# A change to a kernel

A Trainium2 kernel in Tile. Each change is traced through the code before it is run; then its result is given, and at the end why.

## The inputs

From the reference program:

~~~python
D_MODEL = 1024
BATCH = 1
SEQ = 512
DEPTH = 2
N_MIXERS = 2
HEAD_DIM = 128
N_MAIN_HEADS = 12
N_MEM_HEADS = 4
N_MEM = 256
INNER = (N_MAIN_HEADS + N_MEM_HEADS) * HEAD_DIM
MAIN_W = N_MAIN_HEADS * HEAD_DIM
MEM_W = N_MEM_HEADS * HEAD_DIM
RET_KEY_DIM = HEAD_DIM // 2
BLOCK_Q = 128
RET_CHUNK = 128
ROPE_BASE = 10000.0
EPS = 1e-6
NEG = -1e30
FOX_IN = 3 * MAIN_W + N_MAIN_HEADS + MEM_W + INNER
RET_IN = 2 * N_MAIN_HEADS * RET_KEY_DIM + MAIN_W + MEM_W + INNER
N_FOX = len(range(0, DEPTH, N_MIXERS))
N_RET = len(range(1, DEPTH, N_MIXERS))
DEPTH_2 = 1
CHUNK = 64
CONV_A_GROUPS = 8
CONV_A_GROUP_DIM = D_MODEL // 16
CONV_A_DIM = CONV_A_GROUPS * CONV_A_GROUP_DIM
CONV_A_WIDTH = 3
DN_HEADS = 4
DN_HEAD_DIM = D_MODEL // 8
DN_DIM = DN_HEADS * DN_HEAD_DIM
DN_CONV_WIDTH = 4
MIX_DIM = CONV_A_DIM + DN_DIM
IN_PROJ_DIM = 3 * CONV_A_DIM + 4 * DN_DIM + 2 * DN_HEADS
N_GROUPS = 4
EXPERTS_PER_GROUP = 8
N_EXPERTS = N_GROUPS * EXPERTS_PER_GROUP
TOP_K = 2
def setup_inputs(seed=0):
    out = dict(first_inputs(seed))
    for name, value in second_inputs(seed + 1).items():
        if name != "x":
            out[name + "_2"] = value
    return out
def setup_inputs(seed=0):
    import zlib
    import numpy as np
    out = dict(_drawn_inputs(seed))
    spreads = {}
    factors = {'mem_norm_g': 6.966}
    for name, (base, spread) in spreads.items():
        noise = np.random.default_rng([zlib.crc32(name.encode()), seed]).standard_normal(out[name].shape)
        drawn = base * np.exp(spread * noise) if base else spread * noise
        out[name] = __import__('jax').numpy.asarray(drawn.astype(out[name].dtype))
    for name, factor in factors.items():
        out[name] = (out[name] * factor).astype(out[name].dtype)
    return out
~~~

## The kernel

This version passes the check below. Parts that the changes do not touch are left out, as marked.

~~~python
import math
from contextlib import ExitStack
import numpy as np
import concourse.bass as bass
import concourse.tile as tile
from concourse import mybir
from concourse.bass import ds
F32 = mybir.dt.float32
F32R = mybir.dt.float32r
I32 = mybir.dt.int32
U32 = mybir.dt.uint32
BF16 = mybir.dt.bfloat16
# ... lines 13 to 17 left out
P = 128
S = 512
NT = S // P
D = 1024
KD = D // P
# ... lines 23 to 25 left out
MAIN = NH * P
INNER = (NH + NMH) * P
EPS = 1e-6
NE = 32
FF = 512
CAP = 64
NPAIR = NE // 2
SLOTS = NE * CAP
# ... lines 34 to 44 stand in the diff
PARTS = {2: (0, 6), 4: (6, 4), 7: (10, 6)}
SB = 32
CA = ["ident", "negpos"]
CM = ["ones", "iota", "ustrict", "eend"]
# ... lines 49 to 51 left out
LANES = S // LB
# ... lines 53 to 104 left out
class Model:
# ... lines 106 to 112 left out
    def pool(self, name, bufs=1, space=None, stack=None, side=None):
# ... lines 114 to 119 left out
    def mm(self, o, l, r, start, stop):
        self.nc.tensor.matmul(o, l, r, start=start, stop=stop)
    def tr(self, o, i):
        n = i.shape[0]
        b = i.base_partition() if callable(getattr(i, "base_partition", None)) else 0
        self.nc.tensor.transpose(o, i, self.ident[b:b + n, b:b + n])
# ... lines 126 to 128 left out
    def rsqrt(self, pool, v, tag, scale=1.0, eps=0.0, eng=None):
        V = eng or self.nc.vector
        p, n = v.shape
# ... lines 132 to 155 stand in the diff
    def piece(self, *srcs, pool=None):
        nc = self.nc
        raws, sps = self.wpools[(self.npiece % 5 % 2 if pool is None else pool) % len(self.wpools)]
        self.npiece += 1
        k = srcs[0].shape[1]
        n = srcs[0].shape[2] * len(srcs)
# ... lines 162 to 167 left out
        nc.scalar.activation(h, raw, AF.Copy)
        nc.vector.tensor_tensor(l, raw, h.bitcast(F32), op=ALU.subtract)
        return (h.rearrange("p (k n) -> p k n", k=k), l.rearrange("p (k n) -> p k n", k=k))
    def halves(self, *srcs):
        return [self.piece(*[a[:, c * 4:c * 4 + 4, :] for a in srcs]) for c in range(2)]
# ... lines 173 to 178 stand in the diff
            h = pool.tile(shape, F32R, tag=tag + "h", name=tag + "h")
            l = pool.tile(shape, F32R, tag=tag + "l", name=tag + "l")
        nc.scalar.activation(h, src, AF.Copy, scale=scale)
        if isinstance(scale, float) and scale == 1.0:
            self.last = nc.vector.tensor_tensor(l, src, h.bitcast(F32), op=ALU.subtract)
        else:
            nc.vector.scalar_tensor_tensor(out=l, in0=src, scalar=scale, in1=h.bitcast(F32),
                                           op0=ALU.mult, op1=ALU.subtract)
        return h, l
    def split1(self, pool, src, tag, shape, scale=1.0):
        h, l = (pool.tile(shape, F32R, tag=tag + n, bufs=1, name=tag + n) for n in "hl")
        return self.split_a(None, src, tag, None, scale, h, l)
# ... lines 191 to 199 left out
    def att(self):
        return self.patt.tile([P, 512], F32, tag="att", name="att")
    def trp(self):
        return self.ptr.tile([P, 512], F32, tag="att", name="trp")
    def proj_T(self, w, hs, n=S, m=P, cuts=1):
        H, L = w
        hH, hL = hs
        ps = self.acc()
# ... lines 208 to 215 left out
    def proj_few(self, pool, src, c0, m, hs, cuts=1):
        nc = self.nc
        hH, hL = hs
# ... lines 219 to 224 left out
        ps = self.acc()
# ... lines 226 to 234 left out
    def proj_tok(self, ps, w, hs, t):
        hH, hL = hs
        for k in range(KD):
            H, L = w[k // 4]
# ... lines 239 to 258 left out
        ps = self.trp()
# ... lines 260 to 262 left out
        j = self.junkp.tile([P, D], BF16, tag=self.junkt, name="junk")
        self.nc.scalar.activation(j[:, :x.shape[1]], x, AF.Square, accum_out=o)
    def gain(self, pool, row, tag="gb"):
        gb = pool.tile([P, D], F32, tag=tag, name=tag)
# ... lines 267 to 279 left out
    def norm_rows(self, x, xg, t, gb, hs):
        ss = self.sm.tile([P, 1], F32, tag="ss", name="ss")
        self.square(x, ss)
        self.nc.gpsimd.tensor_tensor(xg, x, gb, op=ALU.mult)
        self.scale_rows(xg, self.rsqrt(self.sm, ss, "rs", 1.0 / D, EPS))
        self.to_feat(xg, t, hs)
    def norm_steps(self, pool, gb, hs):
        nc = self.nc
        xg = [pool.tile([P, D], F32, tag=f"xs{t}", name="xs") for t in range(NT)]
        ss = [pool.tile([P, 2], F32, tag=f"ss{t}", name="ss") for t in range(NT)]
# ... lines 290 to 295 left out
                a = self.sm.tile([P, 1], F32, tag="ss", name="ssa")
# ... lines 297 to 299 left out
    def norm2_steps(self, pool, gf, g2, hs):
        nc = self.nc
        V, G = nc.vector, nc.gpsimd
        xg = [pool.tile([P, D], F32, tag=f"xs{t}", name="xs") for t in range(NT)]
        ss = [pool.tile([P, 2, 2], F32, tag=f"ss{t}", name="ss") for t in range(NT)]
        s1 = pool.tile([P, NT], F32, tag="s1", name="s1")
        G.tensor_tensor(g2, g2, gf, op=ALU.mult)
# ... lines 307 to 330 left out
        self.sm = self.pool("sm", 2)
# ... lines 332 to 342 left out
        self.hs = (self.hp.tile([P, KD, S], F32R, tag="hH", name="hH"),
                   self.hp.tile([P, KD, S], F32R, tag="hL", name="hL"))
        d2, dense = ExitStack(), ExitStack()
# ... lines 346 to 350 left out
        self.junkp, self.junkt = self.pool("junk", 1, stack=dense), "junk"
# ... lines 352 to 369 left out
            a = self.sm.tile([P, 1], F32, tag="ss", name="ssa")
# ... lines 371 to 401 left out
        self.rp = self.pool("rp", 1, side="right")
# ... lines 403 to 435 left out
        th = pool.tile([P, n], F32, tag=thtag, bufs=thb, name="th")
        nc.scalar.activation(th, src, AF.Tanh, scale=0.5)
# ... lines 438 to 441 left out
        t = pool.tile([P, 512], F32, tag="ot", name="ot")
# ... lines 443 to 446 left out
    def fox(self):
        nc, A = self.nc, self.A
        V, SC, G = nc.vector, nc.scalar, nc.gpsimd
# ... lines 450 to 455 left out
        ps = self.proj_few(cp, Wr[:, :, 3 * MAIN:3 * MAIN + NH], 0, NH, self.hs)
# ... lines 457 to 462 left out
        V.tensor_scalar(out=ab, in0=xf, scalar1=-1.0, scalar2=None, op0=ALU.mult)
        V.tensor_tensor(ab, ab, xf, op=ALU.max)
        SC.activation(ab, ab, AF.Exp, scale=-1.0)
        SC.activation(ab, ab, AF.Ln, bias=1.0)
        V.scalar_tensor_tensor(out=xf, in0=xf, scalar=0.0, in1=ab, op0=ALU.min, op1=ALU.subtract)
        V.tensor_tensor_scan(ab, self.ones_row(cp), xf, initial=0.0, op0=ALU.mult, op1=ALU.add)
# ... lines 469 to 472 left out
        wk = self.pool("foxw", 2, stack=st)
        heads = []
        for pr in range(8):
# ... lines 476 to 485 left out
            if pr < 6:
# ... lines 487 to 491 left out
                wv = self.halves(Wr[:, :, 2 * MAIN + c0:2 * MAIN + c0 + 256])
                v = [wk.tile([P, NT, 256], F32R, tag=n, bufs=1, name=n) for n in ("vh", "vl")]
                v3 = wk.tile([P, 256], F32, tag="v3", bufs=1, name="v3")
# ... lines 495 to 525 left out
    def fox_head(self, wk, cd, h, qT, kT, v, v3):
        nc = self.nc
        V, SC, G = nc.vector, nc.scalar, nc.gpsimd
# ... lines 529 to 570 left out
    def pair(pool, h, l, bufs=1):
# ... lines 572 to 576 left out
    def mem_head(self, wk, h, qT, pT, tags):
        nc = self.nc
        km, vm = zip(*[self.kv_views(a) for a in self.kv])
        V, SC = nc.vector, nc.scalar
# ... lines 581 to 583 left out
        for i in range(2):
# ... lines 585 to 592 left out
            for u in range(2):
                t = 2 * i + u
                SC.activation(s[:, u, :], ps[:, u * 256:(u + 1) * 256], AF.Exp, bias=nm[:, t:t + 1],
                              accum_out=rs[:, t:t + 1])
# ... lines 597 to 610 left out
    def out_proj(self, W, h0, heads, steps=None):
        nc = self.nc
        r0, nq = h0 * P, len(heads) // 2
        Wr = W[r0:r0 + len(heads) * P, :].rearrange("(k p) n -> p k n", p=P)
        def mms(ps, t, kq, w, f, e):
            H, L = w
# ... lines 617 to 622 left out
        for nh in range(2):
# ... lines 624 to 633 left out
            for t in range(NT):
                for kq in range(c, nq):
                    mms(pst[t], t, kq, w[kq], False, kq == nq - 1)
                xv = self.x[:, t, nh * 512:(nh + 1) * 512]
# ... lines 638 to 643 left out
    def out_router(self, W, heads):
        nc, A, rp = self.nc, self.A, self.rp
        V, SC = nc.vector, nc.scalar
        wr = self.rtp.tile([P, KD, 36], F32, tag="wr", name="wr")
        nc.sync.dma_start(wr[:, :, 0:4], A["router_group_w_2"][0].rearrange("(k p) n -> p k n", p=P))
        nc.sync.dma_start(wr[:, :, 4:36], A["router_expert_w_2"][0].rearrange("(k p) n -> p k n", p=P))
        V.tensor_tensor(wr, wr, self.vec["fg"][:, :, None].to_broadcast([P, KD, 36]), op=ALU.mult)
        self.gv = rp.tile([P, KD], F32, tag="gv", name="gv")
        nc.sync.dma_start(self.gv, A["ffn_norm_g_2"][0].rearrange("(n k) -> n k", k=KD))
        self.lgg = rp.tile([P, NT, 8], F32, tag="lgg", name="lgg")
        nc.gpsimd.memset(self.lgg, -3e38)
        self.lge = rp.tile([P, NT, NE], F32, tag="lge", name="lge")
        self.ss4 = rp.tile([P, NT], F32, tag="ss4", name="ss4")
# ... lines 657 to 665 stand in the diff
        self.eend = rp.tile([P, P], F32, tag="eend", name="eend")
        V.tensor_copy(self.onesb, self.const(cm, "ones"))
        V.tensor_copy(self.ustb, self.const(cm, "ustrict"))
        V.tensor_copy(self.eend, self.const(cm, "eend"))
        V.tensor_scalar(out=self.e64b, in0=self.eend[0:1, :], scalar1=float(-CAP), scalar2=None, op0=ALU.add)
        xH = rp.tile([P, NT, D], F32R, tag="xH", name="xH")
        xL = rp.tile([P, NT, D], F32R, tag="xL", name="xL")
        self.xs = (xH, xL)
        def columns(t, nh):
            ps = self.trp()
# ... lines 676 to 701 left out
            j = self.junkp.tile([P, D], BF16, tag=self.junkt, name="junk")
            SC.activation(j, self.x[:, t, :], AF.Square, accum_out=self.ss4[:, t:t + 1])
        def mms(ps, t, kq, w, f, e):
            H, L = w
# ... lines 706 to 712 left out
        for nh in range(2):
# ... lines 714 to 720 left out
            for t in range(NT):
                for kq in (2, 3):
                    mms(pst[t], t, kq, w[kq], False, kq == 3)
                xv = self.x[:, t, nh * 512:(nh + 1) * 512]
# ... lines 725 to 744 left out
    def ret(self):
        nc, A = self.nc, self.A
        V, SC, G = nc.vector, nc.scalar, nc.gpsimd
        st = ExitStack()
        wk = self.pool("retw", 1, stack=st)
# ... lines 750 to 762 left out
        KW = NH * 64
        heads = []
        for pr in range(8):
            z0 = 2 * KW + MAIN + 512 + pr * 256
            if pr < 6:
# ... lines 768 to 770 left out
                wv = self.halves(Wr[:, :, 2 * KW + pr * 256:2 * KW + pr * 256 + 256])
# ... lines 772 to 775 left out
                rot = wk.tile([P, NT, 256], F32, tag="rot", name="rot")
# ... lines 777 to 824 left out
    def ret_pair(self, wk, pr, rot, v, dT, xi, zeta, gc, hm):
        nc = self.nc
        V, SC, G = nc.vector, nc.scalar, nc.gpsimd
        kz = wk.tile([P, NT, P], F32, tag="kz", name="kz")
        for t in range(NT):
            G.tensor_tensor(kz[:, t, :].rearrange("p (j n) -> p j n", j=2),
                            rot[:, t, P:].rearrange("p (j n) -> p j n", j=2),
# ... lines 832 to 838 stand in the diff
        for j in range(2):
            q = wk.tile([P, S], F32, tag=f"qz{j}", name=f"qz{j}")
            SC.activation(q, psq, AF.Copy, scale=hm[:, j:j + 1])
            qz.append(q)
        SC.activation(kT, psk, AF.Copy)
        inn = []
        for j in range(2):
            x = wk.tile([P, NT, P], F32, tag=f"qx{j}", name=f"qx{j}")
            G.tensor_tensor(x, qz[j].rearrange("p (t n) -> p t n", t=NT),
                            xi[:, pr:pr + 1, :].to_broadcast([P, NT, P]), op=ALU.mult)
            qx.append(x)
            ps = self.att()
# ... lines 851 to 859 left out
        for c in range(2):
# ... lines 861 to 878 left out
            sq = wk.tile([P, 512], F32, tag="ot", name="sq")
            SC.activation(sq, po, AF.Square)
            ss = self.sm.tile([P, 4], F32, tag="rss", name="rss")
# ... lines 882 to 887 left out
    def dn(self):
        nc, A = self.nc, self.A
        V, SC, G = nc.vector, nc.scalar, nc.gpsimd
        st = ExitStack()
        cp = self.pool("dnc", 1, stack=st, side="right")
        wk = self.pool("dnw", 1, stack=st, side="right")
# ... lines 894 to 901 left out
        ps = self.proj_few(cp, Wr[:, :, 3488:3592], 96, 8, self.hs, cuts=2)
# ... lines 903 to 913 left out
        V.tensor_scalar(out=beta, in0=beta, scalar1=0.5, scalar2=0.5, op0=ALU.mult, op1=ALU.add)
        V.tensor_scalar(out=hb, in0=beta, scalar1=0.5, scalar2=None, op0=ALU.mult)
        V.tensor_tensor(x, bv[:, :, 4:8], db[:, None, :].to_broadcast([P, NT, 4]), op=ALU.add)
        V.tensor_scalar(out=u, in0=x, scalar1=-1.0, scalar2=None, op0=ALU.mult)
        V.tensor_tensor(u, u, x, op=ALU.max)
        SC.activation(u, u, AF.Exp, scale=-1.0)
        SC.activation(u, u, AF.Ln, bias=1.0)
        V.scalar_tensor_tensor(out=u.rearrange("p t h -> p (t h)"), in0=x.rearrange("p t h -> p (t h)"), scalar=0.0,
                               in1=u.rearrange("p t h -> p (t h)"), op0=ALU.max, op1=ALU.add)
        SC.activation(al, al, AF.Exp)
        V.tensor_scalar(out=al, in0=al, scalar1=-1.0, scalar2=None, op0=ALU.mult)
        V.tensor_tensor(gg, u, al[:, None, :].to_broadcast([P, NT, 4]), op=ALU.mult)
        pg = self.trp()
        self.mm(pg[:, :16], C["uincl"], gg.rearrange("p t h -> p (t h)"), True, True)
        V.tensor_copy(Gc.rearrange("p t h -> p (t h)"), pg[:, :16])
        pg = self.trp()
# ... lines 930 to 935 left out
        V.scalar_tensor_tensor(out=nbG.rearrange("p t h -> p (t h)"), in0=beta.rearrange("p t h -> p (t h)"),
                               scalar=-1.0, in1=eG.rearrange("p t h -> p (t h)"), op0=ALU.mult, op1=ALU.mult)
# ... lines 938 to 973 left out
        V = nc.vector
# ... lines 975 to 980 left out
        V.tensor_scalar(out=X, in0=a, scalar1=-1.0, scalar2=None, op0=ALU.mult)
# ... lines 982 to 994 left out
        V = nc.vector
# ... lines 996 to 1000 left out
        V.tensor_scalar(out=y, in0=cp[:, 0:S], scalar1=wv(0), scalar2=None, op0=ALU.mult)
# ... lines 1002 to 1004 left out
    def short_conv(self, wk, ct, Wr, C):
        nc = self.nc
        V, SC, G = nc.vector, nc.scalar, nc.gpsimd
# ... lines 1008 to 1015 left out
        V.tensor_tensor(y, y, pss[2], op=ALU.mult)
        sq = wk.tile([P, S], F32, tag="cs", bufs=2, name="csq")
        SC.activation(sq, y, AF.Square)
        ps = self.trp()
        for t in range(NT):
            self.tr(ps[:, t * P:(t + 1) * P], sq[:, t * P:(t + 1) * P])
        ss = self.sm.tile([P, 2 * NT], F32, tag="css", name="css")
# ... lines 1023 to 1030 left out
        V.scalar_tensor_tensor(out=o, in0=pb, scalar=self.vec["ag"][:, ct:ct + 1], in1=y, op0=ALU.mult, op1=ALU.mult)
        return self.split_a(self.op, o, "o", [P, S])
    def dn_head(self, wk, h, Wr, C, sc):
        nc = self.nc
        V, SC, G = nc.vector, nc.scalar, nc.gpsimd
        cw = self.vec["cw"]
        B4 = [P, NT, P]
        def T4(tag, bufs=1):
# ... lines 1039 to 1048 left out
        ss = self.sm.tile([P, 2 * NT], F32, tag="dss", name="dss")
        Kh, Qh, vb = T4("Kh", 2), T4("Qh", 2), T4("vb", 2)
        for n, (nm, c0) in enumerate((("k", 2048), ("q", 1536), ("v", 2560))):
# ... lines 1052 to 1055 left out
            th = wk.tile([P, S], F32, tag="dtmp", bufs=2, name="th")
# ... lines 1057 to 1072 left out
        gb = T4("gb")
        nc.sync.dma_start(gb, self.gd[:, h:h + 1, :].rearrange("t h n -> h t n").to_broadcast(B4))
        tmp = T4("dtmp", 2)
        V.tensor_tensor(tmp, gb, per_tok(Gh), op=ALU.subtract)
# ... lines 1077 to 1082 left out
        SC.activation(E, E, AF.Exp, scale=-1.0)
# ... lines 1084 to 1095 left out
        A = E
# ... lines 1097 to 1106 left out
        V.tensor_tensor(ET, v4(pI), ET, op=ALU.mult)
        kdec = T4("kdec", 2)
        G.tensor_tensor(kdec, Kh, per_tok(ekd), op=ALU.mult)
# ... lines 1110 to 1162 left out
        for t in range(NT):
# ... lines 1164 to 1192 left out
            if t >= NT - 2:
                lo = 0 if t < NT - 1 else t
                r = self.rsqrt(self.sm, s4[:, lo:t + 1], "do%d" % (t - lo), 1.0 / P, EPS)
                for u in range(lo, t + 1):
                    SC.activation(on[:, u, :], on[:, u, :], AF.Copy, scale=r[:, u - lo:u - lo + 1])
        po = self.att()
        for t in range(NT):
            self.tr(po[:, t * P:(t + 1) * P], on[:, t, :])
        yield po
    def moe(self, psd):
        nc, A = self.nc, self.A
        V, SC, G = nc.vector, nc.scalar, nc.gpsimd
        st = self.ctx
        mc = self.pool("mc", 1, stack=st)
# ... lines 1207 to 1213 stand in the diff
        for p in range(NPAIR):
            w = {}
            for j in range(2):
# ... lines 1217 to 1219 left out
            blks.append(dict(base=float(p * P), io=io3, w=w, n=2, e=et[:, p, :], cut=p == NPAIR - 1))
        nb = NPAIR
        self.blk0 = blks[0]
        self.route(mc)
        for b in blks:
            b["dest"] = self.dest
        psd.close()
# ... lines 1227 to 1267 stand in the diff
        V, SC = nc.vector, nc.scalar
        wk = self.wk
        cnt = [0, 0]
# ... lines 1271 to 1289 left out
        iota = self.io3[:, 0, :]
# ... lines 1291 to 1295 left out
        V.scalar_tensor_tensor(out=fl(lm).rearrange("p (g e) -> p g e", e=8),
                               in0=fl(ne)[:, :, None].to_broadcast([P, NT * 4, 8]), scalar=-1e30,
                               in1=fl(self.lge).rearrange("p (g e) -> p g e", e=8), op0=ALU.mult, op1=ALU.add)
# ... lines 1299 to 1317 left out
        V.scalar_tensor_tensor(out=sl, in0=ge, scalar=float(1 << 20), in1=pp[:, :P], op0=ALU.mult, op1=ALU.add)
# ... lines 1319 to 1323 left out
        self.rt = (oh, ohf, sl, ge, q, sc[3], onesb)
        self.build_S(self.blk0)
        first = self.last
        self.rest(first)
        G = nc.gpsimd
# ... lines 1329 to 1333 left out
        d2, ng, nm, gs = T(1), T(1), T(1), T(2)
        gp, sm = gs[:, :, 0:1], gs[:, :, 1:2]
# ... lines 1336 to 1338 left out
        G.tensor_tensor(d2, m2, m1, op=ALU.subtract)
        G.tensor_tensor(d2, d2, r, op=ALU.mult)
# ... lines 1341 to 1347 left out
        G.tensor_tensor(d2, d2, sm, op=ALU.mult)
        G.tensor_tensor(s, sm, d2, op=ALU.add)
        V.reciprocal(s, s)
        G.tensor_tensor(s, s, gp, op=ALU.mult)
# ... lines 1352 to 1354 left out
        self.gxs = mc.tile([P, NT, 8], F32R, tag="gxs", name="gxs")
        G.tensor_copy(self.gxs[:, :, 0:4], gx)
        G.tensor_tensor(self.gxs[:, :, 4:8], gx, self.gxs[:, :, 0:4].bitcast(F32), op=ALU.subtract)
    def spill(self, mc):
        nc = self.nc
        V = nc.vector
# ... lines 1361 to 1366 left out
        nb = sc[:, 1 * NE:2 * NE]
        V.tensor_scalar(out=nb, in0=cnt, scalar1=float(CAP), scalar2=None, op0=ALU.is_gt)
# ... lines 1369 to 1373 left out
        V.tensor_tensor_scan(end, ones, nb, initial=0.0, op0=ALU.mult, op1=ALU.add)
        base = sc[:, 4 * NE:5 * NE]
        V.tensor_tensor(base, end, nb, op=ALU.subtract)
# ... lines 1377 to 1381 left out
        V.tensor_scalar(out=ebt, in0=ebt, scalar1=float(NE - 1), scalar2=None, op0=ALU.min)
# ... lines 1383 to 1385 left out
        V.tensor_scalar(out=base, in0=base, scalar1=float(CAP), scalar2=float(SLOTS), op0=ALU.mult, op1=ALU.add)
        eend = self.eend[:, :NE]
        V.tensor_tensor(base, base, eend, op=ALU.subtract)
        V.tensor_scalar(out=base, in0=base, scalar1=float(-(1 << 20)), scalar2=None, op0=ALU.add)
        gv = ge.rearrange("p (t n) -> p t n", n=NE)
        V.tensor_tensor(gv, gv, base[:, None, :].to_broadcast([P, NT, NE]), op=ALU.mult)
        V.tensor_tensor(sl, sl, ge, op=ALU.add)
        V.tensor_tensor(q, oh.rearrange("p i t n -> p i (t n)"), sl[:, None, :].to_broadcast([P, 2, P]), op=ALU.mult)
        dest = mc.tile([P, 2 * NT], F32, tag="dest2", name="dest2")
        V.tensor_reduce(dest, q.rearrange("p i (t n) -> p (i t) n", n=NE), axis=AX.X, op=ALU.add)
        return dest, ebt, tab
# ... lines 1397 to 1404 stand in the diff
            db = wk.tile([P, 2 * NT], F32, tag="db", bufs=2, name="db")
            V.tensor_scalar(out=db, in0=dest, scalar1=blk["base"], scalar2=None, op0=ALU.subtract)
            dest = db
        for t in range(NT):
            V.tensor_scalar(out=S3[:, t, :], in0=iof, scalar1=dest[:, t:t + 1], scalar2=None, op0=ALU.is_equal)
            self.last = V.scalar_tensor_tensor(out=S3[:, t, :], in0=iof, scalar=dest[:, NT + t:NT + t + 1],
                                               in1=S3[:, t, :].bitcast(F32), op0=ALU.is_equal, op1=ALU.add)
        blk["S3"] = S3
    def first_T(self, blk):
        nc, wk = self.nc, self.wk
        hT = wk.tile([P, KD, P], F32, tag="mhT", name="mhT")
        xk = [self.x[:, t, :].rearrange("p (n k) -> p k n", k=KD) for t in range(NT)]
        blk["hT"] = hT
        def step(q):
            ps = self.att()
# ... lines 1420 to 1426 stand in the diff
                    nc.scalar.activation(hT[:, k, :], o, AF.Copy, scale=self.gv[:, k:k + 1])
                else:
                    nc.vector.tensor_scalar(out=hT[:, k, :], in0=o, scalar1=self.gv[:, k:k + 1], scalar2=None,
                                            op0=ALU.mult)
        return step
    def gather(self, blk):
# ... lines 1433 to 1459 stand in the diff
                    SC.activation(hT[:, 4 + k, :], pv[:, k, :], AF.Copy, scale=self.gv[:, 4 + k:5 + k])
            else:
# ... lines 1462 to 1484 stand in the diff
        blk["r"] = a[:, 3:4]
        V.tensor_tensor(a[:, 4:5], a[:, 1:2], blk["e"], op=ALU.is_equal)
        V.tensor_scalar(out=a[:, 5:6], in0=a[:, 4:5], scalar1=-1.0, scalar2=1.0, op0=ALU.mult, op1=ALU.add)
        gt = wk.tile([P, 4], F32, tag="gt", bufs=2, name="gt")
        V.tensor_tensor(a[:, 5:6], a[:, 5:6], a[:, 2:3], op=ALU.mult)
        V.scalar_tensor_tensor(out=gt[:, 0:1], in0=a[:, 0:1], scalar=a[:, 4:5], in1=a[:, 5:6], op0=ALU.mult, op1=ALU.add)
        us = gt[:, 2:4]
        if late:
            for j in range(2):
                for i in range(2):
                    V.tensor_copy(us[i * CAP:(i + 1) * CAP, j:j + 1], a[j * CAP:(j + 1) * CAP, 3:4])
# ... lines 1496 to 1501 left out
    def gate_up(self, blk, j, step=None):
        nc, wk = self.nc, self.wk
        w, hT = blk["w"], blk["hT"]
        pg = self.pg.tile([P, 512], F32, tag="pg", name="pg")
        for hf in range(2):
            wt = []
            for n in ("g", "u"):
                x = self.wtile()
                xv = x.rearrange("p (k f) -> p k f", k=4)
                nc.sync.dma_start(xv, w[n, j].rearrange("(p k) f -> p k f", k=KD)[:, hf * 4:hf * 4 + 4, :])
                wt.append(xv)
            for k in range(4):
                kk = hf * 4 + k
                if step and kk % 2 == 0 and kk < 6:
                    step(kk // 2 + 1)
                for i in range(2):
                    self.mm(pg[i * CAP:(i + 1) * CAP, :], hT[:, kk, j * CAP:(j + 1) * CAP], wt[i][:, k, :],
                            kk == 0, kk == KD - 1)
        blk["pg", j] = pg
        if not step:
# ... lines 1522 to 1528 stand in the diff
        i = self.nw % (NWA + NWB)
        self.nw += 1
        return (self.mwa if i < NWA else self.mwb).tile([P, 2048], F32, tag="mw", name="mw")
    def act_T(self, blk, j):
        nc, wk = self.nc, self.wk
        V, SC = nc.vector, nc.scalar
        guk = blk["gu", j].rearrange("p (n k) -> p k n", k=4)
        ps = self.trp()
# ... lines 1537 to 1563 stand in the diff
            for nh in halves:
                for q in range(2):
                    i = q ^ j
                    self.mm(pd[nh][i * CAP:(i + 1) * CAP, q * 256:(q + 1) * 256], h2[:, k, :],
                            x[:, nh * 512 + q * 256:nh * 512 + (q + 1) * 256], k == 0, k == 3)
            return
# ... lines 1570 to 1578 stand in the diff
            yl = wk.tile([P, 512], F32R, tag=f"yl{nh}", name=f"yl{nh}")
            lo, hi = (0, P) if blk["n"] == 2 else (nh * CAP, nh * CAP + CAP)
            pd, ST = blk["pd"][nh][lo:hi, :], [x[lo:hi, :] for x in blk["ST"]]
            h, l = yh[lo:hi, :], yl[lo:hi, :]
            SC.activation(h, pd, AF.Copy)
            V.tensor_tensor(l, pd, h.bitcast(F32), op=ALU.subtract)
            cs = [(slice(0, 256), 0), (slice(256, 512), 1)] if blk["cut"] else [(slice(0, 512), nh)]
            blk["y"].append([(h[:, c], l[:, c], ST[q], c) for c, q in cs])
# ... lines 1587 to 1597 stand in the diff
        V.memset(io3[:, 1, :], -1e9)
        ob = mc.tile([P, 2], F32, tag="ob", name="ob")
# ... lines 1600 to 1603 left out
        with tc.For_i(0, n, 1) as iv:
# ... lines 1605 to 1614 left out
            blk = dict(base=ob[:, 0:1], io=io3, w=w, n=1, e=ecol, dest=dest, cut=False)
            self.build_S(blk)
            self.gather(blk)
            self.gather_T(blk)
            self.slot_T(blk)
            self.gate_up(blk, 0)
            self.act_T(blk, 0)
            self.down(blk, 0)
            self.y_out(blk)
# ... lines 1624 to 1668 stand in the diff
        "w_down_2", "final_norm_g_2"]
def kernel(**inputs):
    import concourse.bacc as _bacc
    import concourse.tile as _tile
    from concourse.bass_utils import run_bass_kernel_spmd as _run
# ... lines 1674 to 1686 left out
~~~

## The check

Each version is built for the chip and then run in the instruction-level simulator with its race detector on. The run must end, and the outputs must be finite and agree with the reference within bounds. A version can fail by a data race, a semaphore race, a deadlock, NaN or inf, wrong values, a read of memory that it has not written, or a refusal by the build. The simulator fills memory that was never written with NaN and refuses most reads of bytes that still belong to an earlier tile. Tile gives a tile its slot at its first write; tiles of one tag take their slots in the order in which the code first writes them, while other ready work may be reordered; a deadlock over slots is found when the kernel is built. The race detector takes semaphore waits and drains, with what follows from them, as order. Queue order serves between TensorE's matmuls and transposes, except in the row-tile case below; on another engine it does not order a compute instruction's write after an earlier compute instruction's read, whatever the distance. It also counts as data races, when nothing orders them, two engines on one PSUM bank and 32-partition quadrant, reads included; two matmuls from different row tiles of one tiling mode into one bank and quadrant; and two Pool instructions in which different Q7 cores both read or both write the same 16 partitions, the cores being counted from each operand's start partition. A wait on an engine's compute instruction covers its earlier compute instructions. Most reads of SBUF or PSUM bytes last written under another tensor's name are refused, padding included.

## Change 1, to the kernel above

~~~diff
--- before.py
+++ after.py
@@ -34,11 +34,12 @@
 MAXOV = 16
 DN_ORDER = "f0 f1 z0 a0 s0 f2 a1 s1 f3 z1 a2 s2 a3 s3 z2 z3"
 NWA = 11
-NWB = 6
+NWB = 7
 SCRATCH = 512
-EARLY = 1
-FPOOL = (1,)
-FORD = (2, 1, 3)
+BIG = 2.0 ** 26
+TAIL = ("p00 p01 y0 p10 c00 a00 g00 c10 a10 g10 p11 y1 q00 q10 c20 a20 c30 c01 a01 q01 g01 c11 a11 q11 g11 c21 a30 q20 "
+        "g20 a21 q30 q21 g21 c31 n0 a31 q31 N0 s01 v00 d00 d01 s1 d1 N2 v3 s2 d2 d3")
+TAIL2 = "q00 q01 q10 q11 q20 q21 q30 q31 N0 N2 v0 d0 v1 d1 v2 d2 v3 d3"
 NWARM = 28
 XB = 3
 LASTP = (0, 1, 1)
@@ -132,24 +133,27 @@
         w = pool.tile([p, n], F32, tag=tag + "w", name=tag + "w")
         r = pool.tile([p, n], F32, tag=tag + "r", bufs=4, name=tag + "r")
         t = pool.tile([p, n], F32, tag=tag + "t", name=tag + "t")
-        big = 2.0 ** 26
-        V.tensor_scalar(out=w, in0=v, scalar1=scale * big, scalar2=eps * big, op0=ALU.mult, op1=ALU.add)
-        V.tensor_scalar(out=r.bitcast(I32), in0=w.bitcast(I32), scalar1=-0.5, scalar2=1597463007.0,
-                        op0=ALU.mult, op1=ALU.add)
+        V.tensor_scalar(out=w, in0=v, scalar1=scale * BIG, scalar2=eps * BIG, op0=ALU.mult, op1=ALU.add)
+        for _ in self.rsqrt_steps(V, w, r, t):
+            pass
+        return r
+    def rsqrt_steps(self, V, w, r, t):
+        pool = V is self.nc.gpsimd
+        yield V.tensor_scalar(out=r.bitcast(I32), in0=w.bitcast(I32), scalar1=-0.5, scalar2=1597463007.0,
+                              op0=ALU.mult, op1=ALU.add)
         for c in (3.0, 12.0, 768.0):
-            if n == 1 and V is self.nc.vector:
-                V.scalar_tensor_tensor(out=t, in0=r, scalar=w, in1=r, op0=ALU.mult, op1=ALU.mult)
+            if w.shape[1] == 1 and not pool:
+                yield V.scalar_tensor_tensor(out=t, in0=r, scalar=w, in1=r, op0=ALU.mult, op1=ALU.mult)
             else:
-                V.tensor_tensor(t, r, r, op=ALU.mult)
-                V.tensor_tensor(t, t, w, op=ALU.mult)
-            if V is self.nc.gpsimd:
-                V.tensor_scalar(out=t, in0=t, scalar1=c, scalar2=-1.0 if c == 768.0 else 1.0,
-                                op0=ALU.subtract, op1=ALU.mult)
-                V.tensor_tensor(r, t, r, op=ALU.mult)
+                yield V.tensor_tensor(t, r, r, op=ALU.mult)
+                yield V.tensor_tensor(t, t, w, op=ALU.mult)
+            if pool:
+                yield V.tensor_scalar(out=t, in0=t, scalar1=c, scalar2=-1.0 if c == 768.0 else 1.0,
+                                      op0=ALU.subtract, op1=ALU.mult)
+                yield V.tensor_tensor(r, t, r, op=ALU.mult)
             else:
-                V.scalar_tensor_tensor(out=r, in0=t, scalar=c, in1=r, op0=ALU.subtract, op1=ALU.mult,
-                                       reverse0=c == 768.0)
-        return r
+                yield V.scalar_tensor_tensor(out=r, in0=t, scalar=c, in1=r, op0=ALU.subtract, op1=ALU.mult,
+                                             reverse0=c == 768.0)
     def dump(self, name, ap):
         if name in self.dbg:
             self.nc.sync.dma_start(self.dbg[name], ap)
@@ -173,6 +177,19 @@
     def after(self, a, b):
         dep = mybir.DependencyInfo(mybir.DependencyClass.NoSync, mybir.DependencyReason.DATA)
         self.tc.add_manual_dep(a.ins, b.ins.name, dep, reason="order")
+    def ordered(self, eng):
+        core = self
+        class Ordered:
+            prev = None
+            def __getattr__(self, name):
+                def call(*a, **k):
+                    ins = getattr(eng, name)(*a, **k)
+                    if self.prev is not None:
+                        core.after(ins, self.prev)
+                    self.prev = ins
+                    return ins
+                return call
+        return Ordered()
     def split_a(self, pool, src, tag, shape, scale=1.0, h=None, l=None):
         nc = self.nc
         if h is None:
@@ -657,9 +674,8 @@
         cm = self.rtp.tile([P, sum(self.off[k][1] for k in CM)], F32, tag="cm", name="cm")
         nc.sync.dma_start(cm, A["cm"])
         iota = self.const(cm, "iota")
-        self.io3 = rp.tile([P, 3, CAP], F32, tag="io3", name="io3")
-        V.tensor_copy(self.io3[:, 0:2, :].rearrange("p a n -> p (a n)"), iota)
-        V.tensor_copy(self.io3[:, 2, :], iota[:, 0:CAP])
+        self.io3 = rp.tile([P, 2, CAP], F32, tag="io3", name="io3")
+        V.tensor_copy(self.io3.rearrange("p a n -> p (a n)"), iota)
         self.onesb = rp.tile([P, P], BF16, tag="onesb", name="onesb")
         self.ustb = rp.tile([P, P], BF16, tag="ustb", name="ustb")
         self.e64b = rp.tile([1, P], BF16, tag="e64b", name="e64b")
@@ -832,7 +848,7 @@
                             zeta[:, 2 * pr:2 * pr + 2, None].to_broadcast([P, 2, 64]), op=ALU.mult)
         psq, psk = self.trp(), self.trp()
         for t in range(NT):
-            self.tr(psq[:, t * P:(t + 1) * P], rot[:, t, :P])
+            self.tr(psq[:, t * P:(t + 1) * P], rot[:, t, :])
             self.tr(psk[:, t * P:(t + 1) * P], rot[:, t, P:])
         kT = wk.tile([P, S], F32, tag="kT", name="kT")
         qz, qx = [], []
@@ -1207,7 +1223,7 @@
         self.mwb = self.pool("mwb", NWB, stack=st)
         wk = self.pool("mwk", 1, stack=st)
         self.wk = wk
-        self.junkp, self.junkt = wk, "gu"
+        self.junkp, self.junkt = wk, "mhT"
         io3 = self.io3
         et = mc.tile([P, NPAIR, 1], F32, tag="et", name="et")
         blks = []
@@ -1227,41 +1243,42 @@
         self.pg = self.pool("pg", 2, PSUM)
         self.pd = self.pool("pd", 1, PSUM)
         self.patt = self.ptr = self.pool("pm", 4, PSUM)
-        ALLP = [(t, n) for n in range(2) for t in range(NT)]
         step = self.first_T(blks[0])
         step(0)
+        blks[0]["first"] = True
         for u in range(2 * nb):
             p, j = divmod(u, 2)
             self.gate_up(blks[p], j, None if u else step)
             if not u:
                 self.gates(blks[0], True)
                 self.gu_out(blks[0], 0)
+                self.act_T(blks[0], 0)
                 self.slot_T(blks[0])
                 self.build_S(blks[1])
                 ov = self.spill(mc)
-            if u:
-                self.down(blks[(u - 1) // 2], (u - 1) % 2)
-            if j == 0 and p:
+                continue
+            if j and p + 1 < nb:
+                self.gather(blks[p + 1])
+            self.down(blks[(u - 1) // 2], (u - 1) % 2)
+            self.act_T(blks[p], j)
+            if j == 0:
                 self.y_out(blks[p - 1])
-            self.act_T(blks[p], j)
-            if u == 1 or j == 0 and 0 < p < nb - 1:
-                self.gather(blks[p + 1])
-            if j == 0:
-                if p:
-                    self.combine(blks[p - 1], ALLP[:4] if p < nb - 1 or not EARLY else ALLP)
-            else:
-                if p and (p < nb - 1 or not EARLY):
-                    self.combine(blks[p - 1], ALLP[4:])
+                self.combine(blks[p - 1], [(t, n) for n in range(2) for t in range(NT)])
+                self.slot_T(blks[p])
                 if p + 1 < nb:
-                    self.gather_T(blks[p + 1])
-                    self.slot_T(blks[p + 1])
-                if p + 2 < nb:
-                    self.build_S(blks[p + 2])
-        self.down(blks[-1], 1)
+                    self.build_S(blks[p + 1])
+            elif p + 1 < nb:
+                self.gather_T(blks[p + 1])
+        wd = blks[-1]["w"]["d", 1].rearrange("(p k) n -> p k n", k=4)
+        wx = [self.wtile().rearrange("p (k n) -> p k n", k=2) for _ in range(2)]
+        for n in range(2):
+            for k in range(2):
+                c = slice(n * 512, (n + 1) * 512)
+                nc.sync.dma_start(wx[k][:, :, c], wd[:, 2 * k:2 * k + 2, c])
         gb = self.wtile()[:, 0:D]
         nc.sync.dma_start(gb, A["final_norm_g_2"][None, :].to_broadcast([P, D]))
         ot = [self.wtile().rearrange("p (t d) -> p t d", t=2) for _ in range(2)]
-        self.final2(gb, ot, blks[-1])
+        self.final2(TAIL, gb, ot, blks[-1], wx)
         self.overflow(mc, wk, io3, gb, ot, *ov)
     def route(self, mc):
         nc = self.nc
@@ -1397,8 +1414,7 @@
     def build_S(self, blk):
         nc, wk = self.nc, self.wk
         V = nc.vector
-        NS = 3 * CAP
-        S3 = wk.tile([P, NT, NS], F32R, tag="S3", name="S3")
+        S3 = wk.tile([P, NT, P], F32R, tag="S3", name="S3")
         iof = blk["io"].rearrange("p a n -> p (a n)")
         dest = blk["dest"]
         if not isinstance(blk["base"], float) or blk["base"]:
@@ -1420,7 +1436,7 @@
             for k in range(2 * q, 2 * q + 2):
                 o = ps[:, k % 2 * P:(k % 2 + 1) * P]
                 for t in range(NT):
-                    self.mm(o, xk[t][:, k, :], blk["S3"][:, t, :P].bitcast(F32), t == 0, t == NT - 1)
+                    self.mm(o, xk[t][:, k, :], blk["S3"][:, t, :].bitcast(F32), t == 0, t == NT - 1)
             for k in range(2 * q, 2 * q + 2):
                 o = ps[:, k % 2 * P:(k % 2 + 1) * P]
                 if k % 2:
@@ -1433,27 +1449,26 @@
         nc, wk = self.nc, self.wk
         hH, hL = self.xs
         S3 = blk["S3"]
-        g = wk.tile([P, D], F32, tag="g", name="g")
+        g = blk["g"] = [wk.tile([P, 512], F32, tag=n, name="g") for n in ("yh0", "yl0")]
         self.gates(blk)
         pss = []
         for q in range(2):
             ps = self.att()
             for t in range(NT):
-                self.mm(ps, S3[:, t, 0:P], hH[:, t, q * 512:(q + 1) * 512], t == 0, False)
-                self.mm(ps, S3[:, t, 0:P], hL[:, t, q * 512:(q + 1) * 512], False, t == NT - 1)
+                self.mm(ps, S3[:, t, :], hH[:, t, :].rearrange("p (n k) -> p n k", k=KD)[:, :, 4 * q:4 * q + 4], t == 0, False)
+                self.mm(ps, S3[:, t, :], hL[:, t, :].rearrange("p (n k) -> p n k", k=KD)[:, :, 4 * q:4 * q + 4], False, t == NT - 1)
             pss.append(ps)
         for q, ps in enumerate(pss):
-            nc.scalar.activation(g[:, q * 512:(q + 1) * 512], ps, AF.Copy, scale=blk["r"])
-        blk["g"] = g
+            nc.scalar.activation(g[q], ps, AF.Copy, scale=blk["r"])
     def gather_T(self, blk):
         nc, wk = self.nc, self.wk
         V, SC = nc.vector, nc.scalar
         hT = wk.tile([P, KD, P], F32, tag="mhT", name="mhT")
-        gk = blk["g"].rearrange("p (n k) -> p k n", k=KD)
         for q in range(2):
+            gk = blk["g"][q].rearrange("p (n k) -> p k n", k=4)
             ps = self.trp()
             for k in range(4):
-                self.tr(ps[:, k * P:(k + 1) * P], gk[:, q * 4 + k, :])
+                self.tr(ps[:, k * P:(k + 1) * P], gk[:, k, :])
             pv = ps.rearrange("p (k n) -> p k n", k=4)
             if q:
                 for k in range(4):
@@ -1462,23 +1477,20 @@
                 V.tensor_tensor(hT[:, 0:4, :], pv, self.gv[:, 0:4, None].to_broadcast([P, 4, P]), op=ALU.mult)
         blk["hT"] = hT
     def slot_T(self, blk):
-        nc, wk = self.nc, self.wk
-        V, SC = nc.vector, nc.scalar
-        Sf = blk["S3"].bitcast(F32)
-        blk["ST"] = []
-        for s in range(2):
-            ps = self.trp()
-            for t in range(NT):
-                self.tr(ps[:, t * P:(t + 1) * P], Sf[:, t, s * CAP:s * CAP + P])
-            x = wk.tile([P, S], F32R, tag=f"ST{s}", bufs=2, name=f"ST{s}")
-            SC.activation(x, ps, AF.Copy)
-            blk["ST"].append(x)
+        wk, SC = self.wk, self.nc.scalar
+        ps = self.trp()
+        for t in range(NT):
+            self.tr(ps[:, t * P:(t + 1) * P], blk["S3"][:, t, :].bitcast(F32))
+        blk["ST"] = [wk.tile([P, S], F32R, tag=f"ST{s}", name=f"ST{s}") for s in range(2)]
+        SC.activation(blk["ST"][0], ps, AF.Copy)
+        for i in range(2):
+            SC.activation(blk["ST"][1][(1 - i) * CAP:(2 - i) * CAP, :], ps[i * CAP:(i + 1) * CAP, :], AF.Copy)
     def gates(self, blk, late=False):
         nc, wk = self.nc, self.wk
         V = nc.vector
         ps = self.trp()
         for t in range(NT):
-            self.mm(ps[:, :8], blk["S3"][:, t, :P], self.gxs[:, t, :], t == 0, t == NT - 1)
+            self.mm(ps[:, :8], blk["S3"][:, t, :], self.gxs[:, t, :], t == 0, t == NT - 1)
         a = wk.tile([P, 8], F32, tag="ga", bufs=2, name="ga")
         V.tensor_copy(a, ps[:, :8])
         V.tensor_tensor(a[:, 0:4], a[:, 0:4], a[:, 4:8], op=ALU.add)
@@ -1522,7 +1534,7 @@
             self.gu_out(blk, j)
     def gu_out(self, blk, j):
         nc, wk, pg = self.nc, self.wk, blk["pg", j]
-        gu = wk.tile([P, FF], F32, tag="gu", name="gu")
+        gu = wk.tile([P, FF], F32, tag="ST1" if "first" in blk and not j else "yl1", name="gu")
         nc.scalar.activation(gu, pg, AF.Copy, scale=blk["us"][:, j:j + 1])
         blk["gu", j] = gu
     def wtile(self):
@@ -1537,27 +1549,20 @@
         for k in range(4):
             self.tr(ps[:, k * P:(k + 1) * P], guk[:, k, :])
         pv = ps.rearrange("p (k i n) -> p k i n", k=4, i=2)
-        th = wk.tile([P, 4, CAP], F32, tag="h2", bufs=2, name="h2")
+        th = wk.tile([P, 4, CAP], F32, tag="h2", name="h2")
         SC.activation(th, pv[:, :, 0, :], AF.Tanh, scale=0.5)
         V.scalar_tensor_tensor(out=th, in0=th, scalar=1.0, in1=pv[:, :, 0, :], op0=ALU.add, op1=ALU.mult)
         V.scalar_tensor_tensor(out=th, in0=th, scalar=0.5, in1=pv[:, :, 1, :], op0=ALU.mult, op1=ALU.mult)
         blk["h2", j] = th
     def down(self, blk, j):
         nc = self.nc
-        w, h2 = blk["w"], blk["h2", j]
         if j == 0:
             blk["pd"] = [self.pd.tile([P, 512], F32, tag=f"pd{i}", name=f"pd{i}") for i in range(2)]
-        wv = w["d", j].rearrange("(p k) n -> p k n", k=4)
-        xv = [self.wtile().rearrange("p (k n) -> p k n", k=2) for _ in range(2)]
-        halves = (0, 1) if j and blk["cut"] else (None,)
-        for nh in halves:
-            for hf in range(2):
-                c = slice(0, D) if nh is None else slice(nh * 512, (nh + 1) * 512)
-                nc.sync.dma_start(xv[hf][:, :, c], wv[:, hf * 2:hf * 2 + 2, c])
-                for k in range(2):
-                    self.down_k(blk, j, hf * 2 + k, xv[hf][:, k, :], (nh,) if nh is not None else (0, 1))
-            if nh is not None:
-                self.y_out(blk, (nh,))
+        for hf in range(2):
+            xv = self.wtile().rearrange("p (k n) -> p k n", k=2)
+            nc.sync.dma_start(xv, blk["w"]["d", j].rearrange("(p k) n -> p k n", k=4)[:, hf * 2:hf * 2 + 2, :])
+            for k in range(2):
+                self.down_k(blk, j, hf * 2 + k, xv[:, k, :], (0, 1))
     def down_k(self, blk, j, k, x, halves):
         h2, pd = blk["h2", j], blk["pd"]
         if blk["cut"]:
@@ -1570,9 +1575,9 @@
         for i in range(2):
             nh = i ^ j
             self.mm(pd[nh][i * CAP:(i + 1) * CAP, :], h2[:, k, :], x[:, nh * 512:(nh + 1) * 512], k == 0, k == 3)
-    def y_out(self, blk, halves=(0, 1)):
+    def y_out(self, blk, halves=(0, 1), engs=None):
         nc, wk = self.nc, self.wk
-        V, SC = nc.vector, nc.scalar
+        V, SC = engs or (nc.vector, nc.scalar)
         blk.setdefault("y", [])
         for nh in halves:
             yh = wk.tile([P, 512], F32R, tag=f"yh{nh}", name=f"yh{nh}")
@@ -1587,11 +1592,13 @@
     def combine(self, blk, parts):
         for t, nh in parts:
             ps = self.att()
-            for h, l, ST, c in blk["y"][nh]:
-                self.mm(ps[:, c], ST[:, t * P:(t + 1) * P], h, True, False)
-                self.mm(ps[:, c], ST[:, t * P:(t + 1) * P], l, False, True)
+            self.combine_mm(blk, t, nh, ps)
             xv = self.x[:, t, nh * 512:(nh + 1) * 512]
             self.nc.vector.tensor_tensor(xv, ps, xv, op=ALU.add)
+    def combine_mm(self, blk, t, nh, ps):
+        for h, l, ST, c in blk["y"][nh]:
+            self.mm(ps[:, c], ST[:, t * P:(t + 1) * P], h, True, False)
+            self.mm(ps[:, c], ST[:, t * P:(t + 1) * P], l, False, True)
     def overflow(self, mc, wk, io3, gb, ot, dest, ebt, tab):
         nc, A, tc = self.nc, self.A, self.tc
         V = nc.vector
@@ -1624,45 +1631,55 @@
             self.combine(blk, [(t, n) for n in range(2) for t in range(NT)])
             V.tensor_scalar(out=ob[:, 0:1], in0=ob[:, 0:1], scalar1=float(CAP), scalar2=None, op0=ALU.add)
             V.tensor_scalar(out=ob[:, 1:2], in0=ob[:, 1:2], scalar1=1.0, scalar2=None, op0=ALU.add)
-            self.final2(gb, ot)
-    def final2(self, gb, ot, blk=None):
-        nc = self.nc
-        V, SC, G = nc.vector, nc.scalar, nc.gpsimd
-        s2 = self.sm.tile([P, 2, NT], F32, tag="fs", name="fs")
+            self.final2(TAIL2, gb, ot)
+    def final2(self, seq, gb, ot, blk=None, wx=None):
+        nc, sm = self.nc, self.sm
+        V, SC, G = self.ordered(nc.vector), self.ordered(nc.scalar), nc.gpsimd
+        s2 = sm.tile([P, 2, NT], F32, tag="fs", name="fs")
         ov = self.out.rearrange("(t p) d -> p t d", p=P)
         H = 512
-        def sums(t, n):
-            if blk:
-                self.combine(blk, [(t, n)])
-            j = self.junkp.tile([P, H], BF16, tag=self.junkt, name="junk")
-            SC.activation(j, self.x[:, t, n * H:(n + 1) * H], AF.Square, accum_out=s2[:, n, t:t + 1])
+        ps, r, steps = {}, {}, {}
         def norm(b):
-            ss = self.sm.tile([P, 2], F32, tag="fss", bufs=2, name="fss")
-            V.tensor_tensor(ss, s2[:, 0, b:b + 2], s2[:, 1, b:b + 2], op=ALU.add)
-            return self.rsqrt(self.sm, ss, "rf", 1.0 / D, EPS)
-        def scale(t, r):
-            x, o, rt = self.x[:, t, :], ot[t // 2][:, t % 2, :], r[:, t % 2:t % 2 + 1]
-            if t in FPOOL:
-                SC.activation(o, x, AF.Copy, scale=rt)
-                G.tensor_tensor(o, o, gb, op=ALU.mult)
-            else:
-                for n in range(2):
-                    c = slice(n * H, (n + 1) * H)
-                    V.scalar_tensor_tensor(out=o[:, c], in0=x[:, c], scalar=rt, in1=gb[:, c],
-                                           op0=ALU.mult, op1=ALU.mult)
-                    if t == 0:
-                        nc.sync.dma_start(ov[:, t, c], o[:, c])
-            if t:
-                nc.sync.dma_start(ov[:, t, :], o)
-        for t, n in ((0, 0), (1, 0), (2, 0), (0, 1), (3, 0), (1, 1)):
-            sums(t, n)
-        r0 = norm(0)
-        for t in range(2, NT):
-            sums(t, 1)
-        scale(0, r0)
-        r1 = norm(2)
-        for t in FORD:
-            scale(t, r1 if t > 1 else r0)
+            w, r[b], t = (sm.tile([P, 2], F32, tag=f"rf{n}{b}", name=f"rf{n}{b}") for n in "wrt")
+            yield V.scalar_tensor_tensor(out=w, in0=s2[:, 0, b:b + 2], scalar=EPS * BIG, in1=s2[:, 1, b:b + 2],
+                                         op0=ALU.add, op1=ALU.add)
+            yield from self.rsqrt_steps(V, w, r[b], t)
+        for op in seq.split():
+            op, i, *n = op
+            i, n = int(i), int(n[0]) if n else None
+            if op == "p":
+                for k in (2 * n, 2 * n + 1):
+                    self.down_k(blk, 1, k, wx[n][:, k % 2, :], (i,))
+                continue
+            if op == "y":
+                self.y_out(blk, (i,), (V, SC))
+                continue
+            if op in "nN":
+                if i not in steps:
+                    steps[i] = norm(i)
+                for _ in steps[i]:
+                    if op == "n":
+                        break
+                continue
+            c = slice(0, D) if n is None else slice(n * H, (n + 1) * H)
+            x, o = self.x[:, i, c], ot[i // 2][:, i % 2, c]
+            rt = r[i // 2 * 2][:, i % 2:i % 2 + 1] if i // 2 * 2 in r else None
+            if op == "c":
+                ps[i, n] = self.att() if n or i < 2 else self.pg.tile([P, H], F32, tag="pg", name="pg")
+                self.combine_mm(blk, i, n, ps[i, n])
+            elif op == "a":
+                V.tensor_tensor(x, ps[i, n], x, op=ALU.add)
+            elif op == "q":
+                j = self.junkp.tile([P, H], BF16, tag=self.junkt, name="junk")
+                SC.activation(j, x, AF.Square, scale=256.0, accum_out=s2[:, n, i:i + 1])
+            elif op == "g":
+                G.tensor_tensor(o, x, gb[:, c], op=ALU.mult)
+            elif op == "s":
+                SC.activation(o, o, AF.Copy, scale=rt)
+            elif op == "v":
+                V.scalar_tensor_tensor(out=o, in0=x, scalar=rt, in1=gb[:, c], op0=ALU.mult, op1=ALU.mult)
+            elif op == "d":
+                nc.sync.dma_start(ov[:, i, c], o)
 _INS = ["x", "mem", "norm_g", "fox_w_in", "fox_b_f", "ret_w_in", "mem_norm_g", "w_mem_kv", "w_out", "final_norm_g",
         "mix_norm_g_2", "w_in_2", "conv_a_w_2", "conv_a_norm_g_2", "dn_conv_w_2", "dn_a_log_2", "dn_dt_bias_2",
         "dn_norm_g_2", "w_out_2", "ffn_norm_g_2", "router_group_w_2", "router_expert_w_2", "w_gate_2", "w_up_2",
~~~

### Trace

1. The hunks in the diff's order.
 - Constants: `NWB` 6→7 (one more `[P, 2048]` F32 slot of tag "mw"). `EARLY`, `FPOOL` and `FORD` go; `BIG`, `TAIL` and `TAIL2` come.
 - `rsqrt` becomes a wrapper over the generator `rsqrt_steps`, on tiles w, r, t.
 - `ordered` wraps an engine and adds NoSync edges.
 - `out_router`: `io3` goes from `[P, 3, CAP]` to `[P, 2, CAP]`.
 - `ret_pair`: the input of the psq transpose goes from `rot[:, t, :P]` to `rot[:, t, :]`.
 - `moe`: junk tag "gu"→"mhT"; the loop is reordered; `wx` tiles carry the last down weights.
 - `build_S` and `first_T`: `S3` is `[P, NT, P]` instead of 192 wide.
 - `gather`/`gather_T`: `g` becomes two `[P, 512]` tiles in tags yh0 and yl0.
 - `slot_T`: one PSUM tile of transposes, three copies, with ST0 and ST1 single-buffered. `gates` follows the new S3 width.
 - `gu_out`: tag ST1 or yl1. `act_T`: h2 single-buffered.
 - `down`, `y_out` and `combine` are split up; `final2` runs from an op string.

2. `rsqrt_steps`. For a DVE column of width 1 the sequence is the integer seed, then per constant one `scalar_tensor_tensor` into t and one into r. The wrapper drains the generator with `for _ in ...: pass`, so every instruction is issued. The lines match the removed ones with `n` replaced by `w.shape[1]`, `V is self.nc.vector` by `not pool`, and a `yield` before each call. Closed by the drain loop.

3. `io3`. It is now 2·64 = 128 wide and is filled by one `tensor_copy` from `iota`, whose former destination `self.io3[:, 0:2, :]` was also 128 wide. Its printed readers take `[:, 0, :]` or the whole flattened 128, and `S3[:, t, :]` is now 128 wide to match. No printed line reads index 2. Closes.

4. `ret_pair`. The shape of `rot` is set by `rot = wk.tile([P, NT, 256], F32, tag="rot", name="rot")`. The argument's width is confirmed inside `ret_pair`: `rot[:, t, P:].rearrange("p (j n) -> p j n", j=2)` is combined with `[P, 2, 64]`, so the part after column 128 is 128 wide and the row is 256 wide.
 - The changed line, at t = 0: `self.tr(psq[:, 0:128], rot[:, 0, :])`. Output `[128, 128]`, input `[128, 256]`.
 - In `tr`, `n = i.shape[0]` = 128, so the identity is `[128, 128]`. The call is `transpose(o, i, ident)`, that is out = in.T @ identity, whose result is `[256, 128]`.
 - Question: might the builder take this as something smaller? With the data as stationary operand, 256 columns exceed the 128×128 stationary limit that the Trainium skill's TensorE page gives as "always". With the data as moving operand, 256 elements stream per partition against an output of 128 per partition. On either reading the result needs 256 output partitions or disagrees with `psq[:, 0:128]`.
 - A transposed `[256, 128]` has no place in a memory of 128 partitions. The neighbouring line still passes `rot[:, t, P:]`, which is `[128, 128]` and legal.
 - t = 1, 2 and 3 have the same shapes: every call is malformed, with no dependence on data or schedule. `ret_pair` is the Python code run at trace time, so the operand is examined when the instruction is built. This is a failure: an operand of illegal shape.

5. SBUF growth. The extra slot costs 2048·4 = 8192 bytes per partition. Released: S3 4·64·4 = 1024; `g` 4096; `gu` 2048; ST0 and ST1 second buffers 2·2048 = 4096; h2 second buffer 1024. That is 12288 bytes in mwk against 8192 added, so moe shrinks by about 4 KiB, aside from the small norm tiles. Closed by the sum.

6. Slot reuse in the loop. u = 0: `gu_out(blks[0], 0)` writes ST1; `act_T` reads it; then `slot_T` writes ST0 and ST1. The read is written before the next tenant's first write, so tag order holds. u = 1: `gather(blks[1])` writes yh0/yl0, `down(blks[0], 0)` reads h2, then `act_T` writes h2 again, and `gather_T` reads yh0/yl0. u = 2: gu in yl1, `down(blks[0], 1)`, `act_T(blks[1], 0)` reads yl1, then `y_out(blks[0])` takes yh0, yl0, yh1, yl1. `combine(blks[0])` reads them with ST of block 0, and only afterwards does `slot_T(blks[1])` take ST. A middle trip, u = 16 (p = 8), repeats this. At u = 31, `p + 1 < nb` is false, so no gather. No cycle appears.

7. `slot_T`. ST1 gets rows 64–127 from `ps[0:64]` and rows 0–63 from `ps[64:128]`: for i = 0 the slice is `CAP:2*CAP`, for i = 1 it is `0:CAP`. Both halves are written, matching the former window starting at column 64 with its wrap (the old third band repeated the first `iota` block). The ScalarE operands are single-input, and PSUM reads are legal there. Closes.

8. `gather`. The moving operand covers 128 n by 4 k, 512 elements into one bank. `gather_T` then views `g[q]` with k = 4 and takes `gk[:, k, :]`, 128 columns each. The order is consistent with `hT[:, q*4 + k]`.

9. `final2`. `SC.activation(..., scale=256.0)` squares to 65536·x², and 65536 = 2^26/1024 = BIG/D. Then w = s2[0] + EPS·BIG + s2[1], the same value as before. In `TAIL`, q00 to q11 all precede `n0`; q20 to q31 precede `N2`; g-products precede `s01`, `s1`, `s2`; `v00` writes o[0,0] before `d00`. `n0` takes one step, which already sets `r[0]`, and `N0` finishes before `s01`. Tags carry n and b, so w, r, t of the two halves stay apart. In `TAIL2` the norms come whole. `wx` is loaded for both halves before the p ops. Closes.

10. `ordered`. Each call adds an edge from the new instruction to the previous one on the same engine, with `a.ins` depending on `b.ins.name` in `after(ins, self.prev)`. TAIL gives producers before consumers, and these edges, each to the call traced before, agree with program order. The waits are still generated per tile.

11. Ranking. The only fault found is step 4: the first traced `ret_pair` builds a transpose of a `[128, 256]` input into a `[128, 128]` output with a `[128, 128]` identity. It does not depend on schedule, and it is met before any simulation. If the builder had let the excess through, wrong values or an out-of-bounds access would be next, but the stationary limit and the shape mismatch make refusal the expected end. The forecast is that the build refuses the kernel at the psq transpose.

Verdict before the run: the build refuses it (chance of passing: 2 in 100).

### Result

The version was refused by the build.

~~~text
AssertionError: matmul output partition dimension mismatch: expected 256 (lhsT free dimension), but got 128
  line 410, in run: self.ret()
  line 812, in ret: on = self.ret_pair(wk, pr, rot, v, dT, xi, zeta, gc, hm)
  line 851, in ret_pair: self.tr(psq[:, t * P:(t + 1) * P], rot[:, t, :])
  line 126, in tr: self.nc.tensor.transpose(o, i, self.ident[b:b + n, b:b + n])
~~~

## Trying a fix

Step 4 of the trace found this fault. The message's 256 is the free width of `rot[:, t, :]`, passed as lhsT; its 128 is the partition count of `psq[:, t * P:(t + 1) * P]`. The line needs its query half, `rot[:, t, :P]`, back, beside the `psk` line's `rot[:, t, P:]`.

~~~diff
--- before.py
+++ after.py
@@ -849,5 +849,5 @@
         psq, psk = self.trp(), self.trp()
         for t in range(NT):
-            self.tr(psq[:, t * P:(t + 1) * P], rot[:, t, :])
+            self.tr(psq[:, t * P:(t + 1) * P], rot[:, t, :P])
             self.tr(psk[:, t * P:(t + 1) * P], rot[:, t, P:])
         kT = wk.tile([P, S], F32, tag="kT", name="kT")
~~~

With `:P` the input is 128 wide, so the transpose gives 128 output partitions, as in the passing kernel. The patch adds no tile and no instruction. The risk is a second fault that the refusal hid: the `moe` part was never built, and its single-buffered `ST0`, `ST1` and `h2`, the shared tags `yh0`, `yl0`, `yl1` and `mhT`, and the ordered edges of `TAIL` could still deadlock or race. The order of first writes recounted in the trace speaks against that. Chance of passing: 88 in 100.

The patched version passed the check.

The pass confirms the cause and shows that the moe part, hidden by the refusal, builds and runs within the check; no hunk of it was tested alone, and the patched version was not run on a chip. The patch cures the fault. It takes back one slice, which the rest of the change does not use. The neighbouring `rot[:, t, P:]` is already 128 wide, so it needs no mending.

## Why change 1 failed

The Trainium skill's TensorE page describes the transpose as `out = in.T @ identity`, with a stationary operand of 128×128. The data is the stationary operand, so its free width sets the output's partition count and may not pass 128. Before the change, `rot[:, t, :P]` kept that width equal to the partitions of `psq`, and `psq` and `psk` each took one half of a row.

On a chip. The build refuses this version, so no program exists and nothing reaches a chip.

The trace in hindsight. The forecast was right, and step 4 decided it and holds: it found the result too tall for `psq`. It left open whether the data is stationary or moving; the message settles that as stationary ("lhsT free dimension"). The code that steps 5 to 10 read is unchanged in the patched version, which passed.

To carry over. When a change touches the input or output slice of a TensorE transpose, check that the input's free size equals the output's partition count and stays within the 128 columns of the stationary operand.
